# A change to a kernel

A Trainium2 kernel in raw Bass. Each change is traced through the code before it is run; then its result is given, and at the end why.

## The inputs

From the reference program:

~~~python
D_MODEL = 1024
BATCH = 1
SEQ = 256
DEPTH = 2
MLA_HEADS = 8
MLA_Q_LORA = 512
MLA_KV_LORA = 256
MLA_NOPE = 128
MLA_ROPE = 64
MLA_V = 128
ROPE_THETA = 10000.0
DIFF_HEADS = 8
DIFF_HEAD_DIM = 64
D_FF_DENSE = 2816
N_EXPERTS = 8
TOP_K = 2
D_FF_EXPERT = 3584
Q_BLOCK = 128
EPS = 1e-6
N_DENSE = (DEPTH + 1) // 2
N_MOE = DEPTH // 2
W_CQ = MLA_Q_LORA
W_CKV = MLA_KV_LORA
W_KR = MLA_ROPE
W_DQ = DIFF_HEADS * 2 * DIFF_HEAD_DIM
W_DK = DIFF_HEADS * 2 * DIFF_HEAD_DIM
W_DV = DIFF_HEADS * 2 * DIFF_HEAD_DIM
D_IN = W_CQ + W_CKV + W_KR + W_DQ + W_DK + W_DV
MLA_OUT = MLA_HEADS * MLA_V
DIFF_OUT = DIFF_HEADS * 2 * DIFF_HEAD_DIM
kernel_name = "hybrid_mla_diffattn_gated_moe_encoder"
~~~

The reference program's inputs, by name, type and shape:

~~~text
x: float32 [1, 256, 1024]
positions: int32 [1, 256]
attn_norm_g: float32 [2, 1024]
w_in: float32 [2, 1024, 3904]
w_gate: float32 [2, 1024, 2048]
mla_q_norm_g: float32 [2, 512]
mla_kv_norm_g: float32 [2, 256]
mla_w_uq: float32 [2, 512, 1536]
mla_w_ukv: float32 [2, 256, 2048]
mla_qn_nope_g: float32 [2, 128]
mla_qn_rope_g: float32 [2, 64]
mla_kn_nope_g: float32 [2, 128]
mla_kn_rope_g: float32 [2, 64]
diff_qn_g: float32 [2, 64]
diff_kn_g: float32 [2, 64]
diff_lam_q1: float32 [2, 64]
diff_lam_k1: float32 [2, 64]
diff_lam_q2: float32 [2, 64]
diff_lam_k2: float32 [2, 64]
diff_subln_g: float32 [2, 128]
w_branch_a: float32 [2, 1024, 1024]
w_branch_b: float32 [2, 1024, 1024]
w_out: float32 [2, 1024, 1024]
ffn_norm_g: float32 [2, 1024]
dense_w_gate: float32 [1, 1024, 2816]
dense_w_up: float32 [1, 1024, 2816]
dense_w_down: float32 [1, 2816, 1024]
moe_w_router: float32 [1, 1024, 8]
moe_w_gate: float32 [1, 8, 1024, 3584]
moe_w_up: float32 [1, 8, 1024, 3584]
moe_w_down: float32 [1, 8, 3584, 1024]
~~~

## The kernel

This version passes the check below. Parts that the changes do not touch are left out, as marked.

~~~python
from contextlib import ExitStack
import numpy as np
import concourse.bass as bass
from concourse import mybir
F32 = mybir.dt.float32
F32R = mybir.dt.float32r
I32 = mybir.dt.int32
ALU = mybir.AluOpType
ACT = mybir.ActivationFunctionType
AX = mybir.AxisListType
P = 128
T = 256
# ... lines 13 to 19 left out
ROPE = 64
# ... lines 21 to 25 left out
EXP_CHUNKS = 3584 // 512
# ... lines 27 to 48 left out
BANKS = ("proj0", "proj1", "stat", "score0", "score1", "trans", "ctx", "val")
PHASES = []
for _l in range(DEPTH):
    PHASES += [
        (("norm", _l, 0), 1, dict(stat=1, sq=2, rs=1, h=DB)),
        (("latent", _l), 1, dict(proj0=2, proj1=2, stat=3, val=1, sq=4, rs=3, lat=3, kr=1, s4=1, s5=1)),
        (("pair", _l), PAIRS, dict(proj0=4, proj1=3, stat=5, score0=3, score1=3, trans=4, ctx=4, val=3,
# ... lines 56 to 61 left out
    if _l % 2 == 0:
        PHASES += [
            (("dense0", _l), 1, dict(proj0=1, proj1=1, silu=1, hid=1, s0=1)),
            (("dense", _l), DENSE_CHUNKS // 2, dict(proj0=2, proj1=2, score0=2, score1=2, trans=2, ctx=2,
                                                    silu=2, hid=2, x=8, s0=1, s1=1, s2=1, s3=1)),
            (("dense1", _l), 1, dict(score0=1, score1=1, trans=1, ctx=1, x=4, s1=1)),
        ]
    else:
        PHASES += [
            (("route", _l), 1, dict(val=2, trans=2, ctx=2, score0=2, score1=2, htok=4, xtok=4)),
# ... lines 72 to 82 left out
MOE_PAIR = dict(proj0=14, proj1=14, trans=14, score0=2, score1=2, ctx=6, val=6, stat=2, hi=84, split=84, used=84,
# ... lines 84 to 93 left out
def slot_count(slot, k, rnd, pair, j=0):
    v = MOE_START.get(f"s{slot}", 0) + k
# ... lines 96 to 98 left out
def step_items(t):
# ... lines 100 to 104 left out
    if t == EXP_CHUNKS:
        return [down, gate, up]
    if t == 2 * EXP_CHUNKS:
# ... lines 108 to 111 left out
def build(nc, x_t, pos_row, pos_col, const, gains, lam_vecs, w_lat, w_heads, w_dqk, w_dv, w_gates, w_merge,
          w_gu, w_dn, w_router, w_exp, out):
    with ExitStack() as ctx:
# ... lines 115 to 118 left out
        slots = [sb(f"slot{s}", [SLOT]) for s in range(6)]
# ... lines 120 to 172 left out
        full = {b: sem(f"{b}_full") for b in BANKS}
        free = {b: sem(f"{b}_free") for b in BANKS}
        slot_full = [sem(f"slot{s}_full") for s in range(6)]
        slot_free = [sem(f"slot{s}_free") for s in range(6)]
# ... lines 177 to 209 left out
        xtok_ready = sem("xtok_ready")
        rounds_ready = sem("rounds_ready")
        gather_ready = sem("gather_ready")
        hi_ready = sem("hi_ready")
        split_ready = sem("split_ready")
        split_free = sem("split_free")
        he_hi_ready = sem("he_hi_ready")
        he_ready = sem("he_ready")
        hidT_hi_ready = sem("hidT_hi_ready")
        hidT_ready = sem("hidT_ready")
        scatter_ready = sem("scatter_ready")
        y_ready = sem("y_ready")
        comb_done = sem("comb_done")
        out_ready = sem("out_ready")
        out_sent = sem("out_sent")
        def c_(name):
            a, b = CONST[name]
            return cst[:, a:b]
        def g_(l, name, j=0):
            a = GAIN[name][0] + j
            return gn[:, l, a:a + 1]
        def blk(ap, b, n=P):
            return ap[:, b * n:(b + 1) * n]
        block = ctx.enter_context(nc.Block())
        @block.sync
        def _(sp):
            sp.dma_start(xT[:], x_t).then_inc(x_in, 16)
            for dst, src in ((cst[:], const), (gn[:], gains), (lamv[:], lam_vecs), (posr[:], pos_row),
                             (posc[:], pos_col)):
                sp.dma_start(dst, src).then_inc(const_in, 16)
            def load(slot, before, src, width=SLOT):
                sp.wait_ge(slot_free[slot], before + 1)
                sp.dma_start(slots[slot][:, 0:width], src).then_inc(slot_full[slot], 16)
            def one(arr, i):
                return arr[bass.ds(i, 1)].rearrange("a p n -> p (a n)")
            for l in range(DEPTH):
                load(4, count(("latent", l), "s4", 0), w_lat[l, :, 0:4096])
                load(5, count(("latent", l), "s5", 0), w_lat[l, :, 4096:4096 + 3072], 3072)
                with sp.Fori(0, PAIRS) as i:
                    for s, arr in enumerate((w_heads, w_dqk, w_dv, w_gates)):
                        load(s, count(("pair", l), f"s{s}", 0, i), one(arr, i + l * PAIRS), arr.shape[2])
                for s, piece in ((4, 0), (5, 1), (0, 2), (1, 3), (2, 4), (3, 5)):
                    load(s, count(("merge", l), f"s{s}", 0), w_merge[l, piece])
                if l % 2 == 0:
                    load(0, count(("dense0", l), "s0", 0), w_gu[0])
                    load(1, count(("dense", l), "s1", 0), w_dn[0], 2048)
                    with sp.Fori(0, DENSE_CHUNKS // 2) as i:
                        load(2, count(("dense", l), "s2", 0, i), one(w_gu, i * 2 + 1))
                        load(3, count(("dense", l), "s3", 0, i), one(w_dn, i * 2 + 1), 2048)
                        load(0, count(("dense", l), "s0", 0, i), one(w_gu, i * 2 + 2))
                        load(1, count(("dense", l), "s1", 1, i), one(w_dn, i * 2 + 2), 2048)
            sp.wait_ge(x_ready, count(("merge", 1), "x", 4))
            sp.dma_start(wr, w_router).then_inc(router_in, 16)
            def experts(rnd):
                with sp.Fori(0, EXPERTS // 2) as pair:
                    def step(t, j=0):
                        for kind, chunk, slot, used in step_items(t):
                            at = chunk * 3 + ("gate", "up", "down").index(kind)
                            idx = pair * (2 * EXP_CHUNKS * 3)
                            idx = idx + at if isinstance(j, int) else idx + j * 6 + at
                            load(slot, slot_count(slot, used, rnd, pair, j), one(w_exp, idx))
                    step(0)
                    for t0 in (1, EXP_CHUNKS + 1):
                        with sp.Fori(0, EXP_CHUNKS // 2) as j:
                            step(t0, j)
                            step(t0 + 1, j)
                        step(t0 + EXP_CHUNKS - 1)
            experts(0)
            sp.wait_ge(rounds_ready, 1)
            n = sp.value_load(nrnd[0:1, 0:1], min_val=1, max_val=MAX_ROUNDS)
            with sp.If(n > 1):
                with sp.Fori(1, n) as rnd:
                    experts(rnd)
            sp.wait_ge(out_ready, 1)
            sp.dma_start(out.rearrange("(t p) d -> p t d", p=P), acc).then_inc(out_sent, 16)
            sp.wait_ge(out_sent, 16)
        @block.tensor
        def _(pe):
            def take(bank, n):
                pe.wait_ge(free[bank], n + 1)
# ... lines 290 to 297 stand in the diff
                for k in range(DB):
                    if k % 4 == 0:
                        pe.wait_ge(sq_ready, count(ph, "sq", k // 4 + 1))
                    m = mm(o[:, 0:T], c_("ones"), merged[:, k], k, DB)
                m.then_inc(full["stat"], 1)
            def latent(l):
                ph = ("latent", l)
                need(4, count(ph, "s4", 0))
                for job in range(2):
                    o = take(f"proj{job}", count(ph, f"proj{job}", 0))
                    for b in range(2):
                        for k in range(DB):
                            if job == 0 and b == 0:
                                pe.wait_ge(h_ready, count(("norm", l, 0), "h", k + 1))
# ... lines 312 to 318 stand in the diff
                    for b in range(2 - job):
                        for k in range(DB):
# ... lines 321 to 327 stand in the diff
                    o = take("stat", count(ph, "stat", s))
                    for k, b in enumerate(blocks):
                        m = mm(o[:, 0:T], c_(ones), gates[:, b], k, len(blocks))
                    m.then_inc(full["stat"], 1)
                pe.wait_ge(lat_ready, count(ph, "lat", 3))
                o = take("val", count(ph, "val", 0))
                mm(o[:, 0:T], c_("rot"), gates[:, 14], 0, 1).then_inc(full["val"], 1)
            def pair(l, i):
                ph = ("pair", l)
                def cn(name, k):
                    return count(ph, name, k, i)
                def stat(g):
                    pe.wait_ge(sq_ready, cn("sq", g + 1))
                    o = take("stat", cn("stat", g))
                    w = T if g == 2 else 2 * T
                    mm(o[:, 0:w], c_("ones" if g < 2 else "half_ones"), sqp[:, g % 2, 0:w], 0, 1)\
                        .then_inc(full["stat"], 1)
                heads = slots[0][:, 0:2560]
                uq = heads[:, 0:1536].rearrange("p (k c) -> p k c", k=QLB)
                ukv = heads[:, 1536:2560].rearrange("p (k c) -> p k c", k=KLB)
                need(0, cn("s0", 0))
                pe.wait_ge(lat_ready, count(("latent", l), "lat", 2))
                o = take("proj0", cn("proj0", 0))
                for h in range(2):
                    for k in range(QLB):
                        m = mm(o[:, h * T:(h + 1) * T], blk(uq[:, k], h), latN[:, k], k, QLB)
                m.then_inc(full["proj0"], 1)
                o = take("proj1", cn("proj1", 0))
                for h in range(2):
                    for k in range(KLB):
                        m = mm(o[:, h * T:(h + 1) * T], blk(ukv[:, k], h), latN[:, QLB + k], k, KLB)
                m.then_inc(full["proj1"], 1)
                o = take("proj0", cn("proj0", 1))
                for k in range(QLB):
                    m = mm(o[:, 0:T], blk(uq[:, k], 2), latN[:, k], k, QLB)
                m.then_inc(full["proj0"], 1)
                o = take("val", cn("val", 0))
                for t in range(TT):
                    for k in range(KLB):
# ... lines 367 to 373 stand in the diff
                for m_, bank, job in ((0, "proj1", 1), (1, "proj0", 2)):
                    o = take(bank, cn(bank, job))
                    for h in range(2):
                        for k in range(DB):
# ... lines 378 to 384 stand in the diff
                for t in range(TT):
# ... lines 386 to 392 stand in the diff
                mm(o[:, 0:T], c_("rot"), qk[:, 2, 0:T], 0, 1).then_inc(full["val"], 1)
                stat(4)
                gw = slots[3][:].rearrange("p (k c) -> p k c", k=DB)
                def gate(bank, job, b0):
                    o = take(bank, cn(bank, job))
                    for b in range(2):
                        for k in range(DB):
                            m = mm(o[:, b * T:(b + 1) * T], blk(gw[:, k], b0 + b), hT[:, k], k, DB)
                    m.then_inc(full[bank], 1)
                pe.wait_ge(qk_ready, cn("qk", 5))
                pe.wait_ge(kr_ready, count(("latent", l), "kr", 1))
                for h in range(2):
                    o = take(f"score{h}", cn(f"score{h}", 0))
                    for q in range(TT):
                        mm(o[:, q * T:(q + 1) * T], qk[:, 0, h * T + q * P:h * T + (q + 1) * P],
                           qk[:, 1, h * T:(h + 1) * T], 0, 2)
                        m = mm(o[:, q * T:(q + 1) * T], qk[64 * h:64 * h + 64, 2, T + q * P:T + (q + 1) * P],
                               krT[64 * h:64 * h + 64, :], 1, 2)
                    m.then_inc(full[f"score{h}"], 1)
                need(3, cn("s3", 0))
                gate("proj1", 2, 0)
                def diff_scores(h):
                    if h == 0:
                        pe.wait_ge(qk_ready, cn("qk", 6))
                    for c in range(2):
                        o = take(f"score{c}", cn(f"score{c}", 1 + h))
                        for q in range(TT):
                            r = slice(64 * c, 64 * c + 64)
                            m = mm(o[:, q * T:(q + 1) * T], qk[r, 3, h * T + q * P:h * T + (q + 1) * P],
                                   qk[r, 4, h * T:(h + 1) * T], 0, 1)
                        m.then_inc(full[f"score{c}"], 1)
                def turn(n, src, ready, value):
                    pe.wait_ge(ready, value)
                    o = take("trans", cn("trans", n))
                    for k in range(TT):
                        for q in range(TT):
                            m = nc.tensor.transpose(o[:, k * T + q * P:k * T + (q + 1) * P],
                                                    src[:, q, k * P:(k + 1) * P], c_("ident"))
                    m.then_inc(full["trans"], 1)
                def weigh(n, v, ready):
                    pe.wait_ge(v_ready, ready)
                    pe.wait_ge(probT_ready, cn("pt", n + 1))
                    o = take("ctx", cn("ctx", n))
                    for k in range(TT):
                        m = mm(o[:, 0:T], v[:, k], probT[:, n % 2, k], k, TT)
                    m.then_inc(full["ctx"], 1)
                diff_scores(0)
                for h in range(2):
                    turn(h, prob[:, h], mla_prob, cn("pn", h + 1))
                for h in range(2):
# ... lines 443 to 449 stand in the diff
                    weigh(2 + h, v_diff[:, :, h * P:(h + 1) * P], cn("v", 2))
            def merge(l):
                ph = ("merge", l)
                jobs = [0, 0]
                def product(slot, b0, src, bank):
                    w = slots[slot][:].rearrange("p (k c) -> p k c", k=DB)
                    o = take(f"proj{bank}", count(ph, f"proj{bank}", jobs[bank]))
                    jobs[bank] += 1
                    for b in range(2):
                        for k in range(DB):
                            m = mm(o[:, b * T:(b + 1) * T], blk(w[:, k], b0 + b), src[:, k], k, DB)
                    m.then_inc(full[f"proj{bank}"], 1)
                pe.wait_ge(free["ctx"], count(("pair", l), "ctx", 4, PAIRS - 1) + 1)
# ... lines 463 to 469 stand in the diff
                    mm(o[:], c_("ones"), merged[:, 2 * g:2 * g + 2].rearrange("p a b -> p (a b)"), 0, 1)\
                        .then_inc(full["stat"], 1)
                pe.wait_ge(ob_ready, count(ph, "ob", 4))
# ... lines 473 to 490 stand in the diff
                    need(slot, count(ph, f"s{slot}", kslot, i))
                    for m_ in range(2):
                        o = take(f"proj{m_}", count(ph, f"proj{m_}", job, i))
                        for b in range(2):
                            for k in range(DB):
                                if ph[0] == "dense0" and m_ == 0 and b == 0:
# ... lines 497 to 503 stand in the diff
                    need(slot, kslot)
                    pe.wait_ge(hid_ready, hid_n)
                    for q, bank in enumerate(("score0", "score1", "trans", "ctx")):
                        o = take(bank, count(ph, bank, job, i))
                        for b in range(2):
# ... lines 509 to 522 stand in the diff
                pe.wait_ge(router_in, 16)
                o = take("val", count(ph, "val", 0))
                for t in range(TT):
                    for k in range(DB):
                        if t == 0:
                            pe.wait_ge(h_ready, count(("norm", l, 1), "h", k + 1))
                        m = mm(o[:, t * EXPERTS:(t + 1) * EXPERTS], hT[:, k, t * P:(t + 1) * P],
                               wr[:, k * EXPERTS:(k + 1) * EXPERTS], k, DB)
                m.then_inc(full["val"], 1)
                for src, banks in ((hT, ("trans", "ctx")), (xT, ("score0", "score1"))):
                    for t in range(TT):
                        for half, bank in enumerate(banks):
                            o = take(bank, count(ph, bank, t))
                            for k in range(4):
                                m = nc.tensor.transpose(o[:, k * P:(k + 1) * P],
                                                        src[:, half * 4 + k, t * P:(t + 1) * P], c_("ident"))
                            m.then_inc(full[bank], 1)
                pe.wait_ge(sel_ready, 1)
                o = take("val", count(ph, "val", 1))
                E = EXPERTS
                mm(o[:, 0:E], c_("before"), rt[:, 0, 0], 0, 1)
                mm(o[:, E:2 * E], c_("before"), rt[:, 0, 1], 0, 2)
                mm(o[:, E:2 * E], c_("ones"), rt[:, 0, 0], 1, 2)
                mm(o[:, 2 * E:3 * E], c_("ones"), rt[:, 0, 0], 0, 2)
                mm(o[:, 2 * E:3 * E], c_("ones"), rt[:, 0, 1], 1, 2).then_inc(full["val"], 1)
            def experts(rnd):
                with pe.Fori(0, EXPERTS // 2) as pair_:
                    def cn(name, k, j=0, per_j=0):
                        return moe_count(name, k, rnd, pair_, j, per_j)
                    def gather(par, half):
                        if half == 0:
                            pe.wait_ge(gather_ready, cn("g", par + 1))
                        bank = ("ctx", "val")[half]
                        o = take(bank, cn(bank, par))
                        for b in range(4):
                            for t in range(TT):
                                c = (half * 4 + b) * P
                                m = mm(o[:, b * CAP:(b + 1) * CAP], htok[:, t, c:c + P], G[par][:, t], t, TT)
                        m.then_inc(full[bank], 1)
                    def scatter_matrix(par):
# ... lines 563 to 568 stand in the diff
                        pe.wait_ge(y_ready, cn("y", par + 1))
                        for t in range(TT):
                            for half, bank in enumerate(("ctx", "val")):
                                o = take(bank, cn(bank, 2 + 2 * par + t))
# ... lines 573 to 579 stand in the diff
                        par = 0 if t < EXP_CHUNKS else 1
                        def granule(n):
                            n = n + granules_before(t)
                            pe.wait_ge(split_ready, cn("split", n + 1, j, 12))
                            return w_hi[n % RING][:], w_lo[n % RING][:]
                        def gate_up(m_, n0):
                            o = take(f"proj{m_}", cn(f"proj{m_}", t, j, 2))
                            if t in (0, EXP_CHUNKS) and m_ == 0:
                                pe.wait_ge(he_ready, cn("he", par + 1))
                            for half in range(2):
                                h, lo_ = granule(n0 + half)
                                for k in range(4):
# ... lines 592 to 605 stand in the diff
                            looped = not isinstance(j, int)
                            if c == 0 and not looped:
                                for b in range(2):
                                    take(f"score{b}", cn(f"score{b}", own))
                            pe.wait_ge(hidT_ready, cn("ht", t, j, 2))
                            for half in range(2):
                                h, lo_ = granule(n0 + half)
                                for k in range(2):
                                    f = half * 2 + k
                                    for b in range(2):
                                        m = exact(ps[f"score{b}"][:], hidT_hi[:, f], hidT_lo[:, f],
# ... lines 617 to 626 stand in the diff
                            scatter_matrix(0)
                            gate_up(0, 0)
                            gate_up(1, 2)
                        elif t == EXP_CHUNKS:
                            gather(1, 0)
                            turn()
                            gather(1, 1)
# ... lines 634 to 644 stand in the diff
                            turn()
                            gate_up(1, 2)
                            down(4)
                    step(0)
# ... lines 649 to 670 stand in the diff
            with pe.If(n > 1):
                with pe.Fori(1, n) as rnd:
                    experts(rnd)
        @block.scalar
        def _(act):
            def fresh(bank, n):
                act.wait_ge(full[bank], n + 1)
                return ps[bank]
            A = nc.scalar.activation
            def rsqrt(bank_n, at, width, mean):
                o = fresh("stat", bank_n)
                h, c = at
                out_, ms = rsp[:, h, c:c + width], msp[:, h, c:c + width]
                A(ms, o[:, 0:width], ACT.Identity, bias=eps[:, 0:1], scale=mean)
                A(out_, o[:, 0:width], ACT.Ln, bias=eps[:, 0:1], scale=mean)
                act.drain().then_inc(free["stat"], 1)
                A(out_, out_, ACT.Exp, scale=-0.5).then_inc(rs_ready, 1)
            def norm(l, which, x_value):
                ph = ("norm", l, which)
                if x_value:
                    act.wait_ge(x_ready, x_value)
                for half in range(2):
                    A(merged[:, half * 4:half * 4 + 4], xT[:, half * 4:half * 4 + 4], ACT.Square)\
                        .then_inc(sq_ready, 1)
                rsqrt(count(ph, "stat", 0), (0, 0), T, 1.0 / D)
            def latent(l):
                ph = ("latent", l)
                for g, (bank, job, b0, nb) in enumerate((("proj0", 0, 0, 2), ("proj1", 0, 2, 2),
                                                         ("proj0", 1, 4, 2), ("proj1", 1, 6, 1))):
                    o = fresh(bank, count(ph, bank, job))[:, 0:nb * T].rearrange("p (b t) -> p b t", t=T)
                    A(gates[:, 8 + b0:8 + b0 + nb], o, ACT.Copy)
                    A(gates[:, b0:b0 + nb], o, ACT.Square).then_inc(sq_ready, 1)
                    act.drain().then_inc(free[bank], 1)
                for s, n in enumerate((4 * P, 2 * P, ROPE)):
                    if s == 0:
                        act.wait_ge(h_ready, count(("norm", l, 0), "h", DB))
                    rsqrt(count(ph, "stat", s), (s // 2, (s % 2) * T), T, 1.0 / n)
            def pair(l, i):
                ph = ("pair", l)
                def cn(name, k):
                    return count(ph, name, k, i)
                def take(g, bank, job):
                    o = fresh(bank, cn(bank, job))
                    w = T if g == 2 else 2 * T
                    A(qk[:, g, 0:w], o[:, 0:w], ACT.Copy)
                    if g >= 2:
                        act.wait_ge(full["stat"], cn("stat", g - 1))
                    A(sqp[:, g % 2, 0:w], o[:, 0:w], ACT.Square).then_inc(sq_ready, 1)
                    act.drain().then_inc(free[bank], 1)
                def factors(g):
                    w = T if g == 2 else 2 * T
                    if g >= 2:
                        act.wait_ge(qk_ready, cn("qk", (1, 2, 3)[g - 2]))
                    rsqrt(cn("stat", g), (g % 2, 0), w, 1.0 / (P if g < 2 else ROPE))
                take(0, "proj0", 0)
                take(1, "proj1", 0)
                factors(0)
                take(2, "proj0", 1)
                factors(1)
                take(3, "proj1", 1)
                factors(2)
                take(4, "proj0", 2)
                factors(3)
                factors(4)
                for h in range(2):
                    act.wait_ge(mla_max, cn("mx", h + 1))
                    o = fresh(f"score{h}", cn(f"score{h}", 0))
                    for q in range(TT):
                        m = A(prob[:, h, q], o[:, q * T:(q + 1) * T], ACT.Exp, bias=nmx[:, 2 * h + q:2 * h + q + 1],
                              scale=MLA_SCALE, accum_out=sums[:, 2 * h + q:2 * h + q + 1])
                    m.then_inc(mla_exp, 1)
                    act.drain().then_inc(free[f"score{h}"], 1)
                def turned(n):
                    o = fresh("trans", cn("trans", n))
                    if n >= 2:
                        act.wait_ge(full["ctx"], cn("ctx", n - 1))
                    A(probT[:, n % 2].rearrange("p a b -> p (a b)"), o[:], ACT.Copy).then_inc(probT_ready, 1)
                    act.drain().then_inc(free["trans"], 1)
                def diff_exps(h):
                    act.wait_ge(diff_max, cn("dmx", h + 1))
# ... lines 751 to 781 left out
            def route(l):
                ph = ("route", l)
                for name, banks, dst, ready in (("h", ("trans", "ctx"), htok, htok_ready),
                                                ("x", ("score0", "score1"), acc, xtok_ready)):
                    for t in range(TT):
                        for half, bank in enumerate(banks):
                            o = fresh(bank, count(ph, bank, t))
                            A(dst[:, t, half * 512:(half + 1) * 512], o[:], ACT.Copy).then_inc(ready, 1)
# ... lines 790 to 792 left out
            def experts(rnd):
                with act.Fori(0, EXPERTS // 2) as pair_:
                    def cn(name, k, j=0, per_j=0):
                        return moe_count(name, k, rnd, pair_, j, per_j)
                    def gathered(par):
                        for half, bank in enumerate(("ctx", "val")):
                            o = fresh(bank, cn(bank, par))
                            A(he_hi[par][:, half * 4:half * 4 + 4].rearrange("p a b -> p (a b)"), o[:], ACT.Copy)\
                                .then_inc(he_hi_ready, 1)
                    def scatter_matrix(par):
                        o = fresh("stat", cn("stat", par))
                        act.wait_ge(comb_done, cn("comb", par) + 1)
                        A(S[:], o[:, 0:T], ACT.Copy).then_inc(scatter_ready, 1)
                        act.drain().then_inc(free["stat"], 1)
                    def outputs(par):
                        if par:
                            act.wait_ge(comb_done, cn("comb", par) + 1)
                        for b in range(2):
                            o = fresh(f"score{b}", cn(f"score{b}", par))
# ... lines 812 to 814 left out
                            act.drain().then_inc(free[f"score{b}"], 1)
                    def step(t, j=0):
                        items = step_items(t)
                        def high(n):
                            kind, chunk, slot, used = items[n // 2]
                            if n % 2 == 0:
                                act.wait_ge(slot_full[slot], slot_count(slot, used, rnd, pair_, j) * 16 + 16)
                            g = granules_before(t) + n
                            act.wait_ge(split_free, cn("used", g + 1, j, 12))
                            A(w_hi[g % RING][:], slots[slot][:, n % 2 * GRAN:(n % 2 + 1) * GRAN], ACT.Copy)\
# ... lines 825 to 833 left out
                        if t == 0:
# ... lines 835 to 838 left out
                            scatter_matrix(0)
                            high(3)
                            silu_of_gate()
                        elif t == EXP_CHUNKS:
# ... lines 843 to 852 left out
                            scatter_matrix(1)
                        elif t == 2 * EXP_CHUNKS:
# ... lines 855 to 868 left out
                    for t0 in (1, EXP_CHUNKS + 1):
                        with act.Fori(0, EXP_CHUNKS // 2) as j:
                            step(t0, j)
                            step(t0 + 1, j)
                        step(t0 + EXP_CHUNKS - 1)
# ... lines 874 to 905 left out
        def _(dve):
            V = nc.vector
            def fresh(bank, n):
                dve.wait_ge(full[bank], n + 1)
# ... lines 910 to 914 left out
            def setup():
                V.memset(eps[:], EPS).then_inc(eps_set, 1)
                for n, s in enumerate(slot_free + list(free.values()) + [comb_done, scatter_ready] + [split_free] * RING):
# ... lines 918 to 956 left out
            def root(value, at, width):
                dve.wait_ge(rs_ready, value)
                h, c = at
                y, m_ = rsp[:, h, c:c + width], msp[:, h, c:c + width]
                V.scalar_tensor_tensor(m_, m_, -0.5, y, ALU.mult, ALU.mult)
                dve.drain()
                V.tensor_tensor(m_, m_, y, ALU.mult)
                dve.drain()
                V.scalar_tensor_tensor(y, m_, 1.5, y, ALU.add, ALU.mult)
# ... lines 966 to 987 left out
            def pair(l, i):
# ... lines 989 to 1013 left out
                for h in range(2):
                    o = fresh(f"score{h}", cn(f"score{h}", 0))
# ... lines 1016 to 1019 left out
                def diff_logits(h):
                    for c in range(2):
                        o = fresh(f"score{c}", cn(f"score{c}", 1 + h))
                        V.scalar_tensor_tensor(dprob[:, h, c].rearrange("p a b -> p (a b)"),
                                               dist[:].rearrange("p a b -> p (a b)"),
                                               cst[:, bass.ds(i * 2 + (CONST["slope"][0] + h), 1)], o[:],
                                               ALU.mult, ALU.add).then_inc(free[f"score{c}"], 1)
# ... lines 1027 to 1069 left out
            def merge(l):
                ph = ("merge", l)
                jobs = [0, 0]
                def job(bank):
                    o = fresh(f"proj{bank}", count(ph, f"proj{bank}", jobs[bank]))
# ... lines 1075 to 1083 left out
                for half in range(2):
                    for bank in range(2):
                        b = 4 * half + 2 * bank
                        V.tensor_tensor(two(merged, b), job(bank)[:], two(gates, b), ALU.mult)\
                            .then_inc(free[f"proj{bank}"], 1)
                    for bank in range(2):
                        b = 4 * half + 2 * bank
                        V.tensor_tensor(tmp[:].rearrange("p a b -> p (a b)"), job(bank)[:], two(gates, DB + b), ALU.mult)\
                            .then_inc(free[f"proj{bank}"], 1)
# ... lines 1093 to 1096 left out
                for half in range(2):
                    for bank in range(2):
                        b = 4 * half + 2 * bank
                        V.tensor_tensor(two(xT, b), two(xT, b), job(bank)[:], ALU.add).then_inc(x_ready, 1)
                        dve.drain().then_inc(free[f"proj{bank}"], 1)
            def dense(l):
# ... lines 1103 to 1107 left out
                def add(ph, job, i):
                    for q, bank in enumerate(("score0", "score1", "trans", "ctx")):
# ... lines 1110 to 1113 left out
                first, loop, last = ("dense0", l), ("dense", l), ("dense1", l)
                hidden(first, 0, 0, 0)
# ... lines 1116 to 1121 left out
            def route(l):
# ... lines 1123 to 1128 left out
                def best(src, m_, f_, onehot):
                    V.tensor_reduce(sc1[:, m_], src, AX.X, ALU.max)
                    dve.drain()
                    for t in range(TT):
                        V.scalar_tensor_tensor(sc[:, t], src[:, t], sc1[:, m_, t:t + 1], c_("first_wins"),
# ... lines 1134 to 1175 left out
            def experts(rnd):
                place, wt = rt[:, 7], rt[:, 6]
                with dve.Fori(0, EXPERTS // 2) as pair_:
# ... lines 1179 to 1188 left out
                    def gathered(par):
                        for half, bank in enumerate(("ctx", "val")):
                            dve.wait_ge(he_hi_ready, cn("hehi", 2 * par + half + 1))
                            h = he_hi[par][:, half * 4:half * 4 + 4].rearrange("p a b -> p (a b)")
                            m = V.tensor_tensor(he_lo[par][:, half * 4:half * 4 + 4].rearrange("p a b -> p (a b)"),
                                                ps[bank][:], h.bitcast(F32), ALU.subtract)
                            if half:
                                m.then_inc(he_ready, 1)
                            dve.drain().then_inc(free[bank], 1)
                    def combined(par):
                        for t in range(TT):
                            for half, bank in enumerate(("ctx", "val")):
                                o = fresh(bank, cn(bank, 2 + 2 * par + t))
                                a = acc[:, t, half * 512:(half + 1) * 512]
                                m = V.tensor_tensor(a, a, o[:], ALU.add)
                                if t and half:
                                    m.then_inc(comb_done, 1)
                                dve.drain().then_inc(free[bank], 1)
                    def step(t, j=0):
                        items = step_items(t)
                        def low(n):
                            kind, chunk, slot, used = items[n // 2]
                            g = granules_before(t) + n
                            dve.wait_ge(hi_ready, cn("hi", g + 1, j, 12))
                            V.tensor_tensor(w_lo[g % RING][:], slots[slot][:, n % 2 * GRAN:(n % 2 + 1) * GRAN],
                                            w_hi[g % RING][:].bitcast(F32), ALU.subtract).then_inc(split_ready, 1)
                            if n % 2:
                                dve.drain().then_inc(slot_free[slot], 1)
# ... lines 1217 to 1236 left out
                        elif t == EXP_CHUNKS:
# ... lines 1238 to 1247 left out
                        elif t == 2 * EXP_CHUNKS:
# ... lines 1249 to 1262 left out
                    for t0 in (1, EXP_CHUNKS + 1):
                        with dve.Fori(0, EXP_CHUNKS // 2) as j:
                            step(t0, j)
                            step(t0 + 1, j)
                        step(t0 + EXP_CHUNKS - 1)
# ... lines 1268 to 1288 left out
def constants():
# ... lines 1290 to 1303 left out
    half = ROPE // 2
    freq = np.float32(10000.0) ** (-np.arange(half, dtype=np.float32) / np.float32(half))
    put("inv_freq", freq[p % half][:, None])
    put("slope", -(2.0 ** -(np.arange(1, HEADS + 1))) * (1 / DIFF_SCALE))
    return c
def layout(a):
# ... lines 1310 to 1346 left out
    E, C = EXPERTS, EXP_CHUNKS
# ... lines 1348 to 1367 left out
~~~

## The check

Each version is built for the chip and then run in the instruction-level simulator with its race detector on. The run must end, and the outputs must be finite and agree with the reference within bounds. A version can fail by a data race, a semaphore race, a deadlock, NaN or inf, wrong values, a read of memory that it has not written, or a refusal by the build. The simulator fills memory that was never written with NaN and refuses most reads of bytes that still belong to an earlier tile.

## Change 1, to the kernel above

~~~diff
--- before.py
+++ after.py
@@ -290,8 +290,17 @@
                 return ps[bank]
             def need(slot, before):
                 pe.wait_ge(slot_full[slot], before * 16 + 16)
-            def mm(out_, lhsT, rhs, k, n, **kw):
-                return nc.tensor.matmul(out_, lhsT, rhs, start=(k == 0), stop=(k == n - 1), **kw)
+            owed = []
+            def release(sem_):
+                owed.append(sem_)
+            def settle():
+                while owed:
+                    nc.tensor.drain().then_inc(owed.pop(0), 1)
+            def mm(out_, lhsT, rhs, k, n):
+                m = nc.tensor.matmul(out_, lhsT, rhs, start=(k == 0), stop=(k == n - 1))
+                if owed and k < n - 1:
+                    m.then_inc(owed.pop(0), 1)
+                return m
             def norm(l, which):
                 ph = ("norm", l, which)
                 o = take("stat", count(ph, "stat", 0))
@@ -312,7 +321,7 @@
                             c = (k * 4 + job * 2 + b) * P
                             m = mm(o[:, b * T:(b + 1) * T], slots[4][:, c:c + P], hT[:, k], k, DB)
                     m.then_inc(full[f"proj{job}"], 1)
-                nc.tensor.drain().then_inc(slot_free[4], 1)
+                release(slot_free[4])
                 need(5, count(ph, "s5", 0))
                 for job in range(2):
                     o = take(f"proj{job}", count(ph, f"proj{job}", 1))
@@ -321,7 +330,7 @@
                             c = (k * 3 + job * 2 + b) * P
                             m = mm(o[:, b * T:(b + 1) * T], slots[5][:, c:c + P], hT[:, k], k, DB)
                     m.then_inc(full[f"proj{job}"], 1)
-                nc.tensor.drain().then_inc(slot_free[5], 1)
+                release(slot_free[5])
                 for s, (sq_n, ones, blocks) in enumerate(((2, "ones", range(0, 4)), (3, "ones", range(4, 6)),
                                                           (4, "half_ones", range(6, 7)))):
                     pe.wait_ge(sq_ready, count(ph, "sq", sq_n))
@@ -367,7 +376,7 @@
                         m = mm(o[:, t * T:(t + 1) * T], latN[:, QLB + k, t * P:(t + 1) * P],
                                ukv[:, k, 2 * P:4 * P], k, KLB)
                 m.then_inc(full["val"], 1)
-                nc.tensor.drain().then_inc(slot_free[0], 1)
+                release(slot_free[0])
                 stat(0)
                 dqk = slots[1][:].rearrange("p (m k c) -> p m k c", m=2, k=DB)
                 need(1, cn("s1", 0))
@@ -378,7 +387,7 @@
                             m = mm(o[:, h * T:(h + 1) * T], blk(dqk[:, m_, k], h), hT[:, k], k, DB)
                     m.then_inc(full[bank], 1)
                     stat(1 + m_)
-                nc.tensor.drain().then_inc(slot_free[1], 1)
+                release(slot_free[1])
                 dv = slots[2][:, 0:2048].rearrange("p (k c) -> p k c", k=DB)
                 need(2, cn("s2", 0))
                 o = take("val", cn("val", 1))
@@ -386,7 +395,7 @@
                     for k in range(DB):
                         m = mm(o[:, t * T:(t + 1) * T], hT[:, k, t * P:(t + 1) * P], dv[:, k], k, DB)
                 m.then_inc(full["val"], 1)
-                nc.tensor.drain().then_inc(slot_free[2], 1)
+                release(slot_free[2])
                 stat(3)
                 pe.wait_ge(qk_ready, cn("qk", 3))
                 o = take("val", cn("val", 2))
@@ -443,7 +452,7 @@
                     weigh(h, v_mla[:, :, h * P:(h + 1) * P], cn("v", 1))
                 diff_scores(1)
                 gate("proj0", 3, 2)
-                nc.tensor.drain().then_inc(slot_free[3], 1)
+                release(slot_free[3])
                 for h in range(2):
                     turn(2 + h, dprob[:, h, 0], diff_prob, cn("w", h + 1))
                 for h in range(2):
@@ -463,7 +472,7 @@
                 need(4, count(ph, "s4", 0))
                 product(4, 0, oaT, 0)
                 product(4, 2, oaT, 1)
-                nc.tensor.drain().then_inc(slot_free[4], 1)
+                release(slot_free[4])
                 pe.wait_ge(sq_ready, count(ph, "sq", 1))
                 for g in range(4):
                     o = take("stat", count(ph, "stat", g))
@@ -473,18 +482,18 @@
                 need(5, count(ph, "s5", 0))
                 product(5, 0, obT, 0)
                 product(5, 2, obT, 1)
-                nc.tensor.drain().then_inc(slot_free[5], 1)
+                release(slot_free[5])
                 for slot, src in ((0, oaT), (1, obT)):
                     need(slot, count(ph, f"s{slot}", 0))
                     product(slot, 0, src, 0)
                     product(slot, 2, src, 1)
-                    nc.tensor.drain().then_inc(slot_free[slot], 1)
+                    release(slot_free[slot])
                 pe.wait_ge(merged_ready, count(ph, "mg", 4))
                 for slot in (2, 3):
                     need(slot, count(ph, f"s{slot}", 0))
                     product(slot, 0, merged, 0)
                     product(slot, 2, merged, 1)
-                    nc.tensor.drain().then_inc(slot_free[slot], 1)
+                    release(slot_free[slot])
             def dense(l):
                 def gate_up(ph, i, slot, kslot, job):
                     w = slots[slot][:].rearrange("p (m k c) -> p m k c", m=2, k=DB)
@@ -497,7 +506,7 @@
                                     pe.wait_ge(h_ready, count(("norm", l, 1), "h", k + 1))
                                 m = mm(o[:, b * T:(b + 1) * T], blk(w[:, m_, k], b), hT[:, k], k, DB)
                         m.then_inc(full[f"proj{m_}"], 1)
-                    nc.tensor.drain().then_inc(slot_free[slot], 1)
+                    release(slot_free[slot])
                 def down(ph, i, slot, kslot, job, hid_n, parity):
                     w = slots[slot][:, 0:2048].rearrange("p (f c) -> p f c", f=2)
                     h = hid[parity][:, 0:2 * T].rearrange("p (f t) -> p f t", f=2)
@@ -509,14 +518,16 @@
                             for f in range(2):
                                 m = mm(o[:, b * T:(b + 1) * T], blk(w[:, f], 2 * q + b), h[:, f], f, 2)
                         m.then_inc(full[bank], 1)
-                    nc.tensor.drain().then_inc(slot_free[slot], 1)
+                    release(slot_free[slot])
                 first, loop, last = ("dense0", l), ("dense", l), ("dense1", l)
                 gate_up(first, 0, 0, 0, 0)
+                settle()
                 with pe.Fori(0, DENSE_CHUNKS // 2) as i:
                     gate_up(loop, i, 2, 0, 0)
                     down(loop, i, 1, count(loop, "s1", 0, i), 0, count(loop, "hid", 0, i), 0)
                     gate_up(loop, i, 0, 0, 1)
                     down(loop, i, 3, count(loop, "s3", 0, i), 1, count(loop, "hid", 1, i), 1)
+                    settle()
                 down(last, 0, 1, count(last, "s1", 0), 0, count(last, "x", 0) * 0 + START[last]["hid"], 0)
             def route(l):
                 ph = ("route", l)
@@ -563,6 +574,8 @@
                         o = take("stat", cn("stat", par))
                         for t in range(TT):
                             m = nc.tensor.transpose(o[:, t * P:(t + 1) * P], Gw[:, t], c_("ident"))
+                            if owed and t == 0:
+                                m.then_inc(owed.pop(0), 1)
                         m.then_inc(full["stat"], 1)
                     def combine(par):
                         pe.wait_ge(scatter_ready, cn("st", par + 1) + 1)
@@ -573,7 +586,9 @@
                                 mm(o[:], S[:, t * P:(t + 1) * P], yrow[:, half * 512:(half + 1) * 512], 0, 1)\
                                     .then_inc(full[bank], 1)
                     def exact(o, a_hi, a_lo, w_h, w_l, first, last):
-                        nc.tensor.matmul(o, a_hi, w_h, start=first, stop=False)
+                        m = nc.tensor.matmul(o, a_hi, w_h, start=first, stop=False)
+                        if owed:
+                            m.then_inc(owed.pop(0), 1)
                         nc.tensor.matmul(o, a_hi, w_l, start=False, stop=False)
                         return nc.tensor.matmul(o, a_lo, w_h, start=False, stop=last)
                     def step(t, j=0):
@@ -592,14 +607,18 @@
                                     kk = half * 4 + k
                                     m = exact(o[:], he_hi[par][:, kk], he_lo[par][:, kk], blk(h, k, 512),
                                               blk(lo_, k, 512), kk == 0, kk == DB - 1)
-                                m.then_inc(split_free, 1)
-                            nc.tensor.drain().then_inc(full[f"proj{m_}"], 1)
+                                if half == 0:
+                                    m.then_inc(split_free, 1)
+                            m.then_inc(full[f"proj{m_}"], 1)
+                            release(split_free)
                         def turn():
                             pe.wait_ge(hid_ready, cn("hid", t, j, 2))
                             o = take("trans", cn("trans", t - 1, j, 2))
                             for f in range(4):
                                 m = nc.tensor.transpose(o[:, f * CAP:(f + 1) * CAP], hid_e[:, f * P:(f + 1) * P],
                                                         c_("ident"))
+                                if owed and f < 3:
+                                    m.then_inc(owed.pop(0), 1)
                             m.then_inc(full["trans"], 1)
                         def down(n0):
                             own, c = divmod(t - 1, EXP_CHUNKS)
@@ -617,10 +636,12 @@
                                                   h[:, k * D + b * 512:k * D + (b + 1) * 512],
                                                   lo_[:, k * D + b * 512:k * D + (b + 1) * 512],
                                                   c == 0 and f == 0 and not looped, c == EXP_CHUNKS - 1 and f == 3)
-                                m.then_inc(split_free, 1)
-                            if c == EXP_CHUNKS - 1:
-                                nc.tensor.drain().then_inc(full["score0"], 1)
-                                nc.tensor.drain().then_inc(full["score1"], 1)
+                                        if c == EXP_CHUNKS - 1 and f == 3:
+                                            m.then_inc(full[f"score{b}"], 1)
+                                if half == 0 or c < EXP_CHUNKS - 1:
+                                    m.then_inc(split_free, 1)
+                                else:
+                                    release(split_free)
                         if t == 0:
                             gather(0, 0)
                             gather(0, 1)
@@ -634,11 +655,12 @@
                             down(0)
                             gate_up(0, 2)
                             gate_up(1, 4)
+                            scatter_matrix(1)
                             combine(0)
-                            scatter_matrix(1)
                         elif t == 2 * EXP_CHUNKS:
                             turn()
                             down(0)
+                            settle()
                             combine(1)
                         else:
                             gate_up(0, 0)
@@ -649,22 +671,27 @@
                     for par, t0 in enumerate((1, EXP_CHUNKS + 1)):
                         step(t0)
                         step(t0 + 1)
+                        settle()
                         with pe.Fori(1, EXP_CHUNKS // 2) as j:
                             step(t0, j)
                             step(t0 + 1, j)
+                            settle()
                         step(t0 + EXP_CHUNKS - 1)
             pe.wait_ge(const_in, 80)
             for l in range(DEPTH):
                 norm(l, 0)
                 latent(l)
+                settle()
                 with pe.Fori(0, PAIRS) as i:
                     pair(l, i)
+                    settle()
                 merge(l)
                 norm(l, 1)
                 if l % 2 == 0:
                     dense(l)
                 else:
                     route(l)
+            settle()
             experts(0)
             pe.wait_ge(rounds_ready, 1)
             n = pe.value_load(nrnd[0:1, 0:1], min_val=1, max_val=MAX_ROUNDS)
~~~

### Trace

1. The diff in order.
   - `mm` loses `**kw`. A Python list `owed` appears: `release` queues a semaphore, `mm` hangs the oldest on a matmul with `k < n - 1`, and `settle` pays the rest with drains.
   - latent: slots 4 and 5 use `release`.
   - pair: slots 0, 1, 2, 3 use `release`.
   - merge: slots 4, 5, 0, 1, 2, 3.
   - dense: `gate_up` and `down` release, with `settle` before the Fori and at the end of its body.
   - `scatter_matrix`: the t == 0 transpose may pay.
   - `exact`: its first matmul may pay.
   - expert `gate_up`: the last matmul carries `full[proj]`, and the second `split_free` is owed.
   - `turn`: transposes f < 3 may pay.
   - expert `down`: `full[score b]` moves onto the c == 6, f == 3 matmul, and the last `split_free` is owed.
   - t == 7: `scatter_matrix(1)` goes before `combine(0)`.
   - t == 14: `settle` before `combine(1)`. More `settle` calls stand round the Foris and before `experts(0)`.

2. Is an increment on a later matmul a sound release of an earlier read? The Trainium skill's page on TensorE says MATMULs start and complete in program order, with only LDWEIGHTS pulled ahead, and its PSUM page says an engine-attached update fires on completion. A matmul issued after the last reader of slot 4 therefore completes after it. Every payment is on a later instruction than its `release`, so the release is never early.

3. Can one instruction get two increments? In `mm`, payment needs k < n-1. Callers attach `full` to the last m: k = 7 of 8, 3 of 4, 1 of 2, or (0, 1), where 0 < 0 fails. In `exact` payment goes on the first of three, and the caller gets the third. In `turn` f = 0..2 pay and f = 3 has `full["trans"]`. In `scatter_matrix` t = 0 pays and t = 1 has `full`. In expert `gate_up` half 0 ends with `split_free` and half 1 only with `full`. In `down` with c = 6: f = 3, b = 0 gets `full["score0"]` and b = 1 gets `full["score1"]`, then `release`; half 0 ends at f = 1 with `split_free`. With c < 6 both halves increment directly. No doubling.

4. Are the totals kept across runtime loops, where `owed` is trace-time state? Pair loop: `settle` before it. Trip: slot 0 is owed after `val`, `stat(0)` has n = 1 and pays nothing, and the first dqk matmul (k = 0 of 8) pays. Slot 1 is paid by the dv product. Slot 2 passes `stat(3)`, the rot product and `stat(4)`, and is paid by the score matmul called with `0, 2`. Slot 3 passes the turns and is paid by `weigh`, k = 0 of 2. The closing `settle` is empty. First, middle and last trips all pay four.
   Dense: slot 2 is paid in `down` at f = 0, slot 1 in `gate_up`, slot 0 in the second `down`, slot 3 by `settle`. Four per trip, and the loop enters empty.

5. Does a wait stand between a debt and its payment that needs that debt? Latent: slot 4 owed, then `need(5, ...)`; SP issues load 5 right after load 4, waiting only on `slot_free[5]`. Pair: slot 0 owed, `need(1)`; SP loads 0, 1, 2, 3 of trip i before asking for slot 0 of trip i+1. The same holds for 1 then 2. While slot 2 or 3 is owed the waits are `qk_ready`, `v_ready`, `probT_ready` and banks, none from SP's next trip.
   Dense: SP's order is 2, 3, 0, 1. Slot 1 owed meets `need(0)`, loaded before slot 1 is wanted. Slot 0 owed meets `need(3)`, loaded earlier still. Closed.

6. Merge: slot 4 owed passes the `stat` products (n = 1) and `ob_ready`, then `need(5)`. SP queues slot 5 after a slot 4 load that was already admitted by latent's release. Slot 3's debt leaves `merge` and is paid in `norm(l, 1)` at k = 0, after `sq_ready`, which hangs on `x_ready` from the vector engine's reads of the projections, whose `full` increments did fire. `down(last)` leaves slot 1 owed, paid by the next layer's `norm(l, 0)`; SP meanwhile wants slots 4 and 5 for latent. Before `experts(0)` `settle` leaves nothing. Closed.

7. Expert granules, t = 0: `gate_up(0, 0)` ends with granule 1 owed, and granule 2's first matmul pays. That matmul waits for `split_ready` of granule 2, whose `high(2)` needs granule 2-RING back. The owed one is granule 1, so any RING of 2 or more is enough. After `gate_up(1, 2)` granule 3 is owed and granule 4 in step 1 pays.
   Steady step: granule 1 is owed across `turn`'s wait for `hid_ready`, and granule 3 across `hidT_ready`. A cycle would need the scalar or vector engine to do the split of granule 1+RING before the previous chunk's hidden value. Those orders, and RING, are left out. The one printed fragment has `high(3)` then `silu_of_gate()`, which ties the silu to its own step. Nothing printed makes the cycle.

8. Inner Foris: `settle` after step(t0+1), then the body ends with `settle`. Within a body `down` with c = 0 or 1 pays directly, and the debts of `gate_up` are paid by `turn` and `down`. Per step six increments: 0, 1, 2, 3, 4, 5. Twelve per trip matches `cn("used", ..., j, 12)`. t = 7 starts empty; `down(0)` owes one, `gate_up(0, 2)` pays after `he_ready`. That value depends on `gather(1, 1)`, already issued. `gate_up(1, 4)` leaves one, and `scatter_matrix(1)` pays. t = 14: `settle` pays before `combine(1)`, whose products have n = 1. The next pair starts empty.

9. Could the swap at t = 7 deadlock or race? `scatter_matrix(1)` takes `stat`, freed by the scalar engine's `scatter_matrix(0)` in step 0. It reads `Gw` for par 1. In step 0 the only wait ahead of the read of `Gw` is `gather_ready`, and `gather(1, 0)` has passed `cn("g", 2)` here; the writer's own lines are left out. The scalar copy into the single `S` waits `comb_done`, `cn("comb", 1) + 1`, so combine(0) has read S first. `combine(0)` needs `scatter_ready` and `y_ready`, neither produced by the par 1 transpose. The scalar engine's `scatter_matrix(1)` is the last call in its t = 7 branch, after the lines where outputs(0) would stand. No cycle is printed.

10. Does early `full["score0"]` expose a bank still being written? The last matmul into score0 is f = 3, b = 0, and the following three go to score1, another bank. Likewise `full[proj]` is on the last write to that bank. The reader starts after completion, so no collision.

11. No call printed passes keyword arguments to `mm`, so its new signature is harmless, and no buffer grows.

12. The riskiest access is the read of `Gw` in the moved `scatter_matrix(1)`, closed by `gather_ready` in `gather(1, 0)`. The second risk is a debt held over `hid_ready`, which depends on unseen order. Counts match, payments are late rather than early, and every loop is entered empty. The forecast is a pass, with a small remainder for deadlock.

Verdict before the run: it passes the check (chance of passing: 84 in 100).

### Result

The version passed the check.

## Why change 1 passed

A near version deadlocked:

~~~text
DeadlockException: Deadlock detected!
simulate(): machine quiescent with 5 timeline(s) still parked — deadlock:
  Core 0: SP waits for PE, PE waits for SP.
  The program has branches, so an instruction said to be still to come may never run.
  Core 0: SP is stuck at I-8075 (FusedRegOps, just before kernel.py:242): slot3_free (Sem125) is 6 and must be >= 7. PE I-1463 (Matmult, kernel.py:297) would add 1, but comes 56 instructions after I-1393, where PE is stuck; 8 more instructions would add to it.
[cut]
~~~

From that version to this one:

~~~diff
--- before.py
+++ after.py
@@ -294,4 +294,7 @@
             def release(sem_):
                 owed.append(sem_)
+            def settle():
+                while owed:
+                    nc.tensor.drain().then_inc(owed.pop(0), 1)
             def mm(out_, lhsT, rhs, k, n):
                 m = nc.tensor.matmul(out_, lhsT, rhs, start=(k == 0), stop=(k == n - 1))
@@ -519,4 +522,5 @@
                 first, loop, last = ("dense0", l), ("dense", l), ("dense1", l)
                 gate_up(first, 0, 0, 0, 0)
+                settle()
                 with pe.Fori(0, DENSE_CHUNKS // 2) as i:
                     gate_up(loop, i, 2, 0, 0)
@@ -524,4 +528,5 @@
                     gate_up(loop, i, 0, 0, 1)
                     down(loop, i, 3, count(loop, "s3", 0, i), 1, count(loop, "hid", 1, i), 1)
+                    settle()
                 down(last, 0, 1, count(last, "s1", 0), 0, count(last, "x", 0) * 0 + START[last]["hid"], 0)
             def route(l):
@@ -656,5 +661,5 @@
                             turn()
                             down(0)
-                            nc.tensor.drain().then_inc(owed.pop(0), 1)
+                            settle()
                             combine(1)
                         else:
@@ -667,7 +672,9 @@
                         step(t0)
                         step(t0 + 1)
+                        settle()
                         with pe.Fori(1, EXP_CHUNKS // 2) as j:
                             step(t0, j)
                             step(t0 + 1, j)
+                            settle()
                         step(t0 + EXP_CHUNKS - 1)
             pe.wait_ge(const_in, 80)
@@ -675,6 +682,8 @@
                 norm(l, 0)
                 latent(l)
+                settle()
                 with pe.Fori(0, PAIRS) as i:
                     pair(l, i)
+                    settle()
                 merge(l)
                 norm(l, 1)
@@ -683,4 +692,5 @@
                 else:
                     route(l)
+            settle()
             experts(0)
             pe.wait_ge(rounds_ready, 1)
~~~

`owed` is a Python list, emptied while the code is emitted, but a `pe.Fori` body is emitted once and run many times. The easiest place to break was the dense loop. Its last call, `down(loop, i, 3, ...)`, ends with `release(slot_free[3])`, and no later matmul in the body can carry it.

In the near version that debt was hung on a matmul of `down(last, ...)`, after the loop. SP needs one more `slot3_free` each trip. The message shows 6 where 7 is needed, and the Matmult in `mm` that would add 1 lies beyond PE's stuck point. The 6 fits one increment from setup, likely four pair trips, and one from merge. So the first dense trip's load passes and the second blocks. SP issues slot 3 before slot 0, so PE likely stops at the second trip's `need(0)`; the message does not name that wait.

Here `settle()` at the body's end pays slot 3 by a drain every trip. `settle()` before the loop keeps slot 0's debt from `gate_up(first, ...)` from being emitted inside the body and repaid every trip (not run alone). Within the body slots 2, 1 and 0 are paid by the next product. The rule comes from the code; the message confirms it. Payments on later matmuls are sound because the skill's TensorE page has MATMULs complete in program order.

On a chip. No chip run of this version is shown, and a pass in the simulator leaves that open.

The trace in hindsight. The forecast was right. Step 4 decided it: it asked whether trace-time `owed` keeps its totals across runtime loops, and found slot 3 paid "by `settle`", four per trip. That is exactly what the near version lacked.

Step 9 is false in "the only wait ahead of the read of `Gw` is `gather_ready`": `take("stat", ...)` and the bank takes of `gather` wait there too. The finding does not depend on it.

Step 5's list of the waits while slot 2 or 3 is owed is incomplete: PE also waits on `sq_ready` (in `stat(3)` and `stat(4)`) and `kr_ready` with slot 2 owed, and on `diff_prob` with slot 3 owed. Within one trip none of these needs SP's next load, so that finding stands too.

Step 7 rested on left-out lines (`RING` and the scalar and vector step orders), and step 9 on the left-out writer of `Gw`. The pass settles in the simulator that the debts held over `hid_ready` and `hidT_ready` close no cycle, and that the moved `scatter_matrix(1)` neither races nor deadlocks there.

To carry over. When semaphore increments are deferred through a Python list while code is emitted, check that the list is empty at entry to each runtime loop and at the end of its body, so that each trip pays exactly what it owes. Check too that no wait between a debt and its payment needs that debt.
